# A change to a kernel

A Trainium2 kernel in raw Bass. Each change is traced through the code before it is run; then its result is given, and at the end why.

## The inputs

From the reference program:

~~~python
D_MODEL = 1024
BATCH = 1
SEQ = 512
DEPTH = 2
GRID_W = 64
CTX_LEN = 256
HEAD_DIM = 64
ATTN_W = D_MODEL // 2
N_Q_HEADS = ATTN_W // HEAD_DIM
N_KV_HEADS = max(1, N_Q_HEADS // 4)
GQA_GROUP = N_Q_HEADS // N_KV_HEADS
KV_W = N_KV_HEADS * HEAD_DIM
ROPE_AXIS_DIM = HEAD_DIM // 2
ROPE_THETA = 10000.0
Q_BLOCK = 128
FOURIER_W = D_MODEL // 4
FOURIER_GROUPS = 4
FOURIER_GROUP_DIM = FOURIER_W // FOURIER_GROUPS
HYENA_W = D_MODEL - ATTN_W - FOURIER_W
HYENA_BANDS = 16
HYENA_EMB = 1 + 2 * HYENA_BANDS
HYENA_FILTER_W = 64
HYENA_FAST_DECAY = 0.3
HYENA_SLOW_DECAY = 1.5
HYENA_TARGET = 1e-2
MIX_W = ATTN_W + FOURIER_W + HYENA_W
Q0 = 0
K0 = ATTN_W
V0 = K0 + KV_W
F0 = V0 + KV_W
H0 = F0 + FOURIER_W
IN_W = H0 + 3 * HYENA_W
D_FF = int(math.ceil(8 * D_MODEL / 3 / 128)) * 128
NORM_EPS = 1e-6
DEPTH_2 = 1
N_HEADS_DIL = D_MODEL // (2 * HEAD_DIM)
N_HEADS_NA = D_MODEL // (2 * HEAD_DIM)
WIDTH_DIL = N_HEADS_DIL * HEAD_DIM
WIDTH_NA = N_HEADS_NA * HEAD_DIM
NA_Q_ROWS = 4
def setup_inputs(seed=0):
    out = dict(first_inputs(seed))
    for name, value in second_inputs(seed + 1).items():
        if name != "x":
            out[name + "_2"] = value
    return out
def setup_inputs(seed=0):
    import zlib
    import numpy as np
    out = dict(_drawn_inputs(seed))
    spreads = {}
    factors = {'g_q': 8.0,
     'g_k': 8.0,
     'b_hy_conv': 7.871,
     'hy_b1': 2.955,
     'hy_fr1': 8.0,
     'hy_b2': 3.051,
     'hy_fr2': 8.0,
     'b_ffn_conv': 2.693,
     'g_out_dil_2': 3.976,
     'g_out_na_2': 4.962,
     'norm_ffn_g_2': 3.495,
     'b_group_2': 8.0,
     'b_router_2': 8.0,
     'norm_final_g_2': 2.915}
    for name, (base, spread) in spreads.items():
        noise = np.random.default_rng([zlib.crc32(name.encode()), seed]).standard_normal(out[name].shape)
        drawn = base * np.exp(spread * noise) if base else spread * noise
        out[name] = jnp.asarray(drawn.astype(out[name].dtype))
    for name, factor in factors.items():
        out[name] = (out[name] * factor).astype(out[name].dtype)
    return out
~~~

## The kernel

This version passes the check below. Parts that the changes do not touch are left out, as marked.

~~~python
import math
from contextlib import ExitStack
import numpy as np
import concourse.bass as bass
from concourse import mybir
F32 = mybir.dt.float32
F32R = mybir.dt.float32r
U32 = mybir.dt.uint32
ALU = mybir.AluOpType
ACT = mybir.ActivationFunctionType
AX_X = mybir.AxisListType.X
P = 128
D = 1024
KT = D // P
TX, TC = 512, 256
T = TX + TC
DEPTH = 2
HD = 64
NQT = 4
NHY = 6
FF = 2816
PAIRS = 11
CHUNKS = FF // P // PAIRS
NGRP, EPG, DEXP = 4, 4, 256
EPS = 1e-6
SCALE = HD ** -0.5
SLAB = KT * P
RING = 3
MOD_SLABS = DEPTH * 6 * KT
MOD_RING = 12
MOD_GROUP = 4
MOD0 = 16
# ... lines 33 to 35 left out
MOD_COLS = 32
IN_T, OUT_T = 14, KT
UP_T = 2 * PAIRS
FFN_SLABS = UP_T + PAIRS
# ... lines 40 to 43 left out
BLOCKS = TX // P + NGRP - 1
UNITS = BLOCKS * EPG
# ... lines 46 to 48 left out
MR, MS = 8, 10
ROW = D + 8
M_TOK, M_RMS, M_WT = D, D + 1, D + 2
# ... lines 52 to 61 stand in the diff
        S0 = L * LAYER_SLABS
        pairs += [(S0 + n, 1) for n in IN_PAIRS]
# ... lines 64 to 82 stand in the diff
V_LAYER = 288
V2 = DEPTH * V_LAYER
V2_MIX, V2_OUT, V2_FFN = V2, V2 + 8, V2 + 16
# ... lines 86 to 93 left out
def moe_order():
    order = [(0, j) for j in range(4)]
# ... lines 96 to 103 left out
def program(nc, dram, out):
# ... lines 105 to 107 left out
    def place(nbytes):
        o = at[0]
        at[0] += (nbytes + 31) // 32 * 32
        return o
    def sb(name, shape, off, dt=F32):
        return nc.alloc_sbuf_tensor_at(name, shape, dt, offset=off)
    X_O = place(KT * T * 4)
    WRAW_O = place(RING * SLAB * 4)
# ... lines 116 to 119 left out
    BIG = place(KT * T * 4 + 2 * PAIRS * T * 4)
    SCR = place(5 * T * 4)
    x = sb("x", [P, KT, T], X_O)
    wraw = sb("wraw", [P, RING, SLAB], WRAW_O)
# ... lines 124 to 130 left out
    ones = sb("ones", [P, P], place(P * 4))
# ... lines 132 to 137 left out
    cs = sb("cs", [P, KT, MOD_COLS], place(KT * MOD_COLS * 4))
    turned = sb("turned", [P, 8], place(32))
    consts = sb("consts", [P, 16], place(64))
    cconv = sb("cconv", [P, UP_T, 4], place(UP_T * 16))
    stat = sb("stat", [P, 4, 4], place(64))
    rnorm = sb("rnorm", [P, 2, 2], place(16))
    rcol = sb("rcol", [P, T // P], place(T // P * 4))
    goh = sb("goh", [P, TX // P, NGRP], place(64))
    slot_i = sb("slot_i", [P, TX // P], place(32), U32)
# ... lines 147 to 153 stand in the diff
    ACT_O = BIG + KT * T * 4
    ahi = sb("ahi", [P, PAIRS, T], ACT_O, F32R)
    alo = sb("alo", [P, PAIRS, T], ACT_O + PAIRS * T * 4, F32R)
# ... lines 157 to 168 left out
    pxh = sb("pxh", [P, NHY, T], BIG + 8 * T * 4)
# ... lines 170 to 248 left out
    def block_landed(b):
        return sem("blocks_in"), 16 * (BLOCK_ORDER.index(b) + 1)
    def token(b, c):
        return xs[:, b, c:c + 1] if b else meta0[:, c - D:c - D + 1]
    ps = nc.alloc_psum_tensor("ps", [P, 8, 512], F32)
# ... lines 254 to 257 left out
    def sem(*key):
        if key not in names:
            names[key] = nc.alloc_semaphore("_".join(map(str, key)))
        return names[key]
# ... lines 262 to 303 left out
    small_in = sem("small_in")
    def bank2(t):
# ... lines 306 to 311 stand in the diff
        return wlo[:, slot, k * P:(k + 1) * P]
    segs = {T: [(0, TX, 0), (TX, TC, 1)], TX: [(0, TX, 0)]}
# ... lines 314 to 329 left out
    def halves(L):
        hv, before = [], [0]
# ... lines 332 to 367 left out
    def in_ring(r):
        return raw[r % RING], 16 * (r // RING + 1)
# ... lines 370 to 383 left out
    def _(sp):
        sp.dma_start(cs[:, :, 0:2], c_d).then_inc(small_in, 16)
        sp.dma_start(consts[:, :], dram["consts"]).then_inc(small_in, 16)
        for t, name in ((ident, "ident"), (headones, "headones"), (rot, "rot")):
            sp.dma_start(t[:, :], dram[name]).then_inc(consts_in, 16)
        sp.dma_start(vec[:, :], dram["vec"]).then_inc(consts_in, 16)
        sp.dma_start(mod[:, :, :, :].rearrange("p l t s -> p (l t s)"), dram["bmod"]).then_inc(consts_in, 16)
        sp.dma_start(x[:, :, 0:TX], x_d).then_inc(consts_in, 16)
        sp.dma_start(x[:, :, TX:T], ctx_d).then_inc(consts_in, 16)
        def first_mod(n):
            sp.dma_start(mod0(n), dram["w_mod"][n, :, :]).then_inc(landed[n % MOD_RING], 16)
        def fetch(r):
            kind, n = RING_ORDER[r]
            sp.dma_start(wraw[:, r % RING, :], dram["w_all"][r, :, :]).then_inc(raw[r % RING], 16)
        def after(r):
# ... lines 399 to 406 stand in the diff
        fetch(1)
        for n in range(MOD0 // 2, MOD_RING):
            first_mod(n)
        for n in range(MOD_RING, MOD0):
            sp.wait_ge(landed[n % MOD_RING], 16)
            first_mod(n)
# ... lines 413 to 418 stand in the diff
            if h == 2:
                sp.wait_ge(lo_split, O2_SLAB + 2)
            elif h % 2 == 0:
                sp.wait_ge(sem("min_ready"), STEPS2 + 4 * h - 8)
            for a in range(2):
                half, src = table_half(h, a)
                sp.dma_start(table(h)[half, :], src).then_inc(sem("tab_in", h // 2 % 2), 16)
        sp.wait_ge(sem("exp_done"), STEPS2 + 4 * NH2)
# ... lines 427 to 429 left out
        sp.wait_ge(sem("s_ready"), STEPS2 + 4 * NH2)
        group = None
        for n, (u, j) in enumerate(M_ORDER):
# ... lines 433 to 437 left out
            if n >= MR:
                old = M_ORDER[n - MR]
                if old in M_DVE:
                    sp.wait_ge(ring_lo, M_DVE[old] + 1)
                else:
                    sp.wait_ge(pool_lo, M_POOL[old] + 1)
            if b < NGRP:
                src = dram["w_moe"][b, UNIT_SLABS * e + j, :, :]
            else:
                if j == 0 and e == 0:
                    if b == NGRP:
                        sp.wait_ge(sem("routed"), 3)
                    last_group = group
                    group = sp.value_load(gid_i[0:1, b - NGRP:b - NGRP + 1], min_val=0, max_val=NGRP - 1)
                g = last_group if j >= 4 and e == EPG - 1 and (u + 1, 0) in M_AT and M_AT[(u + 1, 0)] < n else group
                src = dram["w_moe"][bass.ds(g, 1), UNIT_SLABS * e + j, :, :].rearrange("a p n -> (a p) n")
# ... lines 454 to 461 stand in the diff
            add_after[L * LAYER_SLABS + IN_T + OUT_T + RING - 1] = (L, "postmix"), W
            add_after[(L + 1) * LAYER_SLABS + RING - 1] = (L, "postffn"), W
        for n in range(N_SLABS):
            slot = n % RING
            pool.wait_ge(hi_split, n + 1)
            pool.tensor_tensor(wlo[:, slot, :], wraw[:, AT_W[n] % RING, :], whi[:, slot, :].bitcast(F32),
# ... lines 468 to 477 left out
            if n in (IN_T + RING - 1, LAYER_SLABS + IN_T + RING - 1):
                pool.wait_ge(sem("o_ready"), UNITS0 * (n // LAYER_SLABS) + 1)
                pool.dma_start(hd5[:, :, :, :], dram["hyf512"]).then_inc(sem("hfwd_in"), 16)
                pool.dma_start(hi5[:, :, :, :], dram["hyi512"]).then_inc(sem("hfwd_in"), 16)
# ... lines 482 to 495 left out
                    m.then_inc(sem("osum_ready"), 1)
        pool.wait_ge(sem("router_in"), 16)
# ... lines 498 to 504 stand in the diff
            pool.tensor_tensor(mlo2[:, n % MS, :], mraw2[:, n % MR, :], mhi2[:, n % MS, :].bitcast(F32),
                               ALU.subtract).then_inc(pool_lo, 1)
        def fetch_block(n):
            b = BLOCK_ORDER[n]
            if n:
# ... lines 510 to 516 stand in the diff
            if n + 1 < BLOCKS:
                fetch_block(n + 1)
# ... lines 519 to 526 stand in the diff
            pe.wait_ge(lo_split, n + 1)
        def tile(n, t, bank, slot, rhs, width, first=False, behind=None):
            if not first:
# ... lines 530 to 551 left out
        def early_tile_end(bank, slot, rhs, width, ready, before):
            for c0, w, b in segs[width]:
                pe.wait_ge(ready, before + 2 * b + 2)
# ... lines 555 to 560 left out
        def first_tiles(n, t, n0, t0, rhs, widths, first, ready, before, between=None, behind=None):
# ... lines 562 to 565 left out
            for k in range(KT):
                if between is not None:
                    between(k)
                pe.wait_ge(ready, before + k + 1)
# ... lines 570 to 619 left out
        def turn_squares(key, width):
            w, _ = token_parts(width)
# ... lines 622 to 632 left out
        def spread(key, width):
            rd = rdiag[:, :, :].rearrange("p t n -> p (t n)")
            half = width // 2
            for z in range(2):
                pe.wait_ge(sem("rdiag_ready"), 2 * nth(key) + z + 1)
                for c0, w, b in segs[width]:
                    a, e = max(c0, z * half), min(c0 + w, z * half + half)
                    if a < e:
                        m = pe.matmul(ps[:, 6 + b, a - c0:e - c0], ones[:, :], rd[:, a:e], start=True, stop=True)
            m.then_inc(sem("r_ready"), 1)
        def mod_sums(src, q, bank, last, done):
            for z, slab in enumerate(src):
                for kk in range(2):
                    c = MOD_COLS * (2 * z + kk)
                    m = pe.matmul(ps[c:c + MOD_COLS, bank, :], cs[:, 4 * q + 2 * z + kk, :], slab[:, kk * 512:kk * 512 + 512],
# ... lines 648 to 654 stand in the diff
        def first_pair(p):
# ... lines 656 to 673 stand in the diff
        mod_turn(0, MOD_BANK[0])
        first_pair(3)
        summed_squares((0, "premix"), T, 0)
        mod_turn(1, MOD_BANK[1])
# ... lines 678 to 690 left out
        for L in range(DEPTH):
# ... lines 692 to 747 left out
            for s in range(IN_T):
# ... lines 749 to 759 left out
                if s in IN_PAIRS:
# ... lines 761 to 763 left out
                    mod_pair(MOD_GROUP * IN_G[L] + 2 * q, 6, IN_G[L] + q // 2)
                if s == IN_PAIRS[2] - 1:
                    mod_turn(IN_G[L], 6)
            for j in range(5):
                pe.wait_ge(acc_free, T0 + IN_T - 2 + j // 2)
                pe.wait_ge(sem("qn_ready"), 5 * L + j + 1)
                pe.matmul(ps[:, rot_bank(L, j), :], rot[:, :], pxq[:, IN_DST[j], 0:TX], start=True, stop=True)\
                  .then_inc(sem("rot_ready"), 1)
# ... lines 772 to 778 stand in the diff
                if tt >= 2:
                    pe.wait_ge(sem("fab_ready"), T // P * L + tt - 1)
# ... lines 781 to 787 left out
            hv, before = halves(L)
            shares = output_shares(L)
            N = len(steps)
            def scores(i):
                j, _, q0, k0, kts = steps[i][:5]
# ... lines 793 to 837 left out
            def transposed(i):
                pe.wait_ge(sem("p_scaled" if i % 2 else "p_ready"), STEPS0 * L // 2 + i // 2 + 1)
                for n in range(before[i], before[i + 1]):
                    _, bank, c0, c1 = hv[n]
# ... lines 842 to 846 left out
            def output(unit, b, parts, first, last):
                j, _, q0, k0, kts = steps[b][:5]
                ht = j + (NQT if k0 else 0)
                c0 = (q0 - k0) // HALF * HALF
                if first:
                    if ht >= 2 and c0 == 0:
                        pe.wait_ge(sem("attn_out"), 2 * NQT * L + ht - 1)
                    for bank in (4, 5):
                        pe.wait_ge(sem(PT_TAKEN[bank]), turned_nth(L, before[b + 1], bank))
# ... lines 856 to 873 left out
            def hy_pair(p):
                mod_pair(MOD_GROUP * HY_G + 2 * p, 3, HY_G + p // 2)
            def early_out(s):
                early_tile(S0 + IN_T + s, T0 + IN_T + s, bank2(T0 + IN_T + s), (S0 + IN_T + s) % RING, h_rhs,
                           T if L == 0 else TX)
            two = L == 0
# ... lines 880 to 886 stand in the diff
                    pe.wait_ge(sem("ut_ready"), T // P * L + tt - 1)
                for c in range(2):
                    m = pe.transpose(ps[:, tt % 2, c * P:c * P + P], pxh[:, 2 + c, folded(tt)], ident[:, :])
# ... lines 890 to 939 left out
            if two:
                pe.wait_ge(sem("hys_ready"), K0 + 3)
                pe.wait_ge(sem("mod_taken"), HY_G + 2)
# ... lines 943 to 947 left out
            for s in range(OUT_T):
# ... lines 949 to 955 left out
                if L == 0 and s in (3, 6):
                    mod_turn(OUT_G + s // 6, 6 + s // 6)
# ... lines 958 to 961 left out
            F0, G0 = S0 + IN_T + OUT_T, T0 + IN_T + OUT_T
            with pe.Fori(0, CHUNKS) as i:
                first_tiles(i * FFN_SLABS + F0, i * FFN_TILES + G0, F0, G0, h_rhs, [W, W], False,
# ... lines 965 to 976 stand in the diff
            spread((L, "postffn"), W)
        def late_rms(k):
# ... lines 979 to 996 left out
        pe.wait_ge(sem("qk_lo"), 5 * DEPTH + 16)
# ... lines 998 to 1217 left out
    def _(act):
        def split(n):
            if n < N_SLABS:
                act.wait_ge(*in_ring(AT_W[n]))
                if n >= RING:
                    act.wait_ge(slab_done, n - 2)
                act.activation(whi[:, n % RING, :], wraw[:, AT_W[n] % RING, :], ACT.Copy).then_inc(hi_split, 1)
        def split_in(i, step, n):
            landing, count = in_ring(AT_W[n])
            act.wait_ge(landing, i * (16 * step // RING) + count)
            act.wait_ge(slab_done, i * FFN_SLABS + (n - 2))
            act.activation(whi[:, n % RING, :], wraw[:, AT_W[n] % RING, :], ACT.Copy).then_inc(hi_split, 1)
# ... lines 1230 to 1232 left out
        def norm_stats(key, width, post):
# ... lines 1234 to 1240 left out
            w, _ = token_parts(width)
            act.activation(nrow[:, 0:w], ps[:, 2, 0:w], ACT.Copy).then_inc(sem("sq_ready"), 1)
# ... lines 1243 to 1249 left out
        def unnormed(key, width, ready, before, gain, bank):
            for k in range(KT):
                act.wait_ge(ready, before + k + 1)
                act.activation(hhi[:, k, 0:width], x[:, k, 0:width], ACT.Copy, scale=gain(k)).then_inc(sem("full_ready"), 1)
# ... lines 1254 to 1257 left out
            w, _ = token_parts(width)
            act.activation(nrow[:, 0:w], ps[:, bank, 0:w], ACT.Copy).then_inc(sem("sq_ready"), 1)
# ... lines 1260 to 1263 left out
        def norm_apply(key, width, afn, bfn, between=None):
            for k in range(KT):
# ... lines 1266 to 1268 left out
                act.activation(nfull[:, k % 2, 0:TX], nt[:, k % 2, 0:TX], ACT.Identity, bias=bfn(k, 0), scale=afn(k, 0))
                for c0, w, b in segs[width]:
                    m = act.activation(hhi[:, k, c0:c0 + w], nt[:, k % 2, c0:c0 + w], ACT.Identity,
                                       bias=bfn(k, b), scale=afn(k, b))
                m.then_inc(sem("full_ready"), 1)
# ... lines 1274 to 1283 stand in the diff
            if k >= 2:
                act.wait_ge(sem("ysq_used"), k - 1)
            act.activation(ysq[:, k % 2, :], x[:, k, :], ACT.Square).then_inc(sem("ysq_ready"), 1)
        act.wait_ge(sem("mod_used"), 2)
        act.activation(mrow[:, :], ps[:, MOD_BANK[0], :], ACT.Copy).then_inc(sem("mod_rows"), 1)
        summed_rms((0, "premix"), T)
        rows(1, MOD_BANK[1])
# ... lines 1291 to 1300 left out
        for L in range(DEPTH):
# ... lines 1302 to 1308 left out
            act.dma_start(cosx[:, :, :], dram["rope"]).then_inc(sem("rope_in"), 16)
            act.dma_start(fl5[:, :, :, :], dram["four512"]).then_inc(sem("ftab_in"), 16)
            act.dma_start(wfo[:, :, :], dram["w_four"][L]).then_inc(sem("ftab_in"), 16)
            act.dma_start(fch[:, :], dram["fourch"]).then_inc(sem("ftab_in"), 16)
            if L == 0:
                act.dma_start(fl2[:, :, :, :], dram["four256"]).then_inc(sem("ftab_in"), 16)
                act.dma_start(slots_d, dram["slot_rows"]).then_inc(sem("router_in"), 16)
# ... lines 1316 to 1322 left out
            def filter_tables():
                act.dma_start(hw3[0:64, :], dram["hy_w3"][L]).then_inc(sem("hfil_in"), 16)
                act.dma_start(hw12[0:33, 0:64], dram["hy_w1"][L]).then_inc(sem("hfil_in"), 16)
                act.dma_start(hw12[0:64, 64:128], dram["hy_w2"][L]).then_inc(sem("hfil_in"), 16)
                act.dma_start(hdel[:, :], dram["deltas"]).then_inc(sem("hfil_in"), 16)
                act.dma_start(hz[0][0:33, :], dram["z512"]).then_inc(sem("hfil_in"), 16)
                if L == 0:
                    act.dma_start(hz[1][0:33, :], dram["z256"]).then_inc(sem("hfil_in"), 16)
# ... lines 1331 to 1341 left out
            for s in range(IN_T):
# ... lines 1343 to 1356 left out
                if s < 6:
# ... lines 1358 to 1361 left out
                    act.activation(pxq[:, IN_DST[s], 0:w], src, ACT.Copy).then_inc(acc_free, 1)
                elif s < 8:
                    act.activation(pxf[:, s - 6, 0:w], src, ACT.Copy).then_inc(acc_free, 1)
# ... lines 1365 to 1379 left out
            for tt in range(ntt):
                act.wait_ge(sem("fst1"), T // P * L + tt + 1)
                act.activation(fab[:, tt, :], ps[:, 6 + tt % 2, :], ACT.Copy).then_inc(sem("fab_ready"), 1)
# ... lines 1383 to 1389 left out
            hv, before = halves(L)
# ... lines 1391 to 1393 left out
            def exponentials(i):
# ... lines 1395 to 1398 left out
                act.activation(pr[:, i % 4, 0:nk], psf[:, 1024 * (i % 2):1024 * (i % 2) + nk], ACT.Exp,
                               bias=stat[:, i % 4, 0:1], scale=-1.0, accum_out=stat[:, i % 4, 1:2])\
# ... lines 1401 to 1425 left out
            for o in range(2):
                for s, c0, nt_ in fseg:
# ... lines 1428 to 1430 left out
                    act.activation(hhi[:, 4 + o, c0:c0 + w], ps[:, 6 + o, 0:w] if s == 0 else ps[:, 5 - o, 0:w],
                                   ACT.Copy).then_inc(sem("four_hi"), 1)
            exponentials(2)
            exponentials(3)
            def transposed_in(i):
                at = steps[i][5]
                for n in range(before[i], before[i + 1]):
                    _, bank, c0, c1 = hv[n]
# ... lines 1439 to 1446 left out
            for i in range(2, max(shares) + 1, 2):
# ... lines 1448 to 1456 left out
                for z in (i, i + 1):
                    if z in shares and shares[z][4] and steps[shares[z][1]][7]:
                        j, _, q0, k0 = steps[shares[z][1]][:4]
# ... lines 1460 to 1470 left out
            if two:
                act.wait_ge(sem("t_ready"), HALVES0)
                act.dma_start(hd2[:, :, :, :], dram["hyf256"]).then_inc(sem("hinv_in"), 16)
                act.dma_start(hin2[:, :, :, :], dram["hyi256"]).then_inc(sem("hinv_in"), 16)
            for tt in range(ntt):
                act.wait_ge(sem("ut_done"), T // P * L + tt + 1)
                act.activation(hut[:, tt, :], ps[:, tt % 2, 0:256], ACT.Copy).then_inc(sem("ut_ready"), 1)
            def filter_in(f):
# ... lines 1479 to 1483 left out
                act.activation(hraw[:, f % 2, 1, :], ps[:, bank + 1, :], ACT.Copy).then_inc(sem("hraw_ready"), 1)
            def signal_in(f):
# ... lines 1486 to 1488 left out
                act.activation(hodd[f % 2][:, :], ps[:, (0, 6, 0)[f] + 1, :], ACT.Copy).then_inc(sem("hu_odd"), 1)
# ... lines 1490 to 1506 left out
            for s in range(OUT_T):
# ... lines 1508 to 1515 left out
                act.activation(y[:, s, 0:W], psf[:, b * 512:b * 512 + W], ACT.Copy).then_inc(acc_free, 1)
# ... lines 1517 to 1525 left out
            F0, G0 = S0 + IN_T + OUT_T, T0 + IN_T + OUT_T
            with act.Fori(0, CHUNKS) as i:
                act.wait_ge(sem("ysq_ready"), i * KT + KT * ffn_nth(L))
                act.activation(consts[:, 15:16], zero_c, ACT.Silu)
                for p in range(PAIRS):
                    for z in range(2):
                        s = 2 * p + z
                        b = bank2(G0 + s)
                        act.wait_ge(slab_done, i * FFN_SLABS + (F0 + s + 1))
                        if p == 0:
                            split_in(i, FFN_STEP[L], F0 + s + RING)
                        if s == 0:
                            act.wait_ge(sem("cconv_ready"), i + (L * CHUNKS + 1))
                        act.activation(up[:, p % 2, z, 0:W], psf[:, b * 512:b * 512 + W], ACT.Identity,
# ... lines 1540 to 1550 stand in the diff
                    elif L:
                        act.wait_ge(sem("act_ready"), i * PAIRS + (L * CHUNKS * PAIRS))
                    act.activation(sil[:, 0:W], up[:, p % 2, 0, 0:W], ACT.Silu).then_inc(sem("silu_done"), 1)
                    act.wait_ge(sem("prod_ready"), i * PAIRS + (L * CHUNKS * PAIRS + p + 1))
                    act.activation(ahi[:, p, 0:W], sil[:, 0:W], ACT.Copy).then_inc(sem("ahi_ready"), 1)
                for o in range(KT):
# ... lines 1557 to 1560 left out
                    act.wait_ge(acc_free, i * FFN_TILES + (G0 + UP_T + o + 1))
# ... lines 1562 to 1568 left out
        act.activation(rkept[:, :], rbc[:, 0:TX], ACT.Copy).then_inc(sem("r_kept"), 1)
# ... lines 1570 to 1573 left out
        for s in range(IN2_T):
# ... lines 1575 to 1577 left out
            if s == 4:
                act.dma_start(below[:, :], dram["below"]).then_inc(sem("tables_in"), 16)
                act.dma_start(namask[:, :], dram["namask"]).then_inc(sem("tables_in"), 16)
# ... lines 1581 to 1617 left out
        act.activation(ss[:, 0, 0:8], ps[:, 5, 0:8], ACT.Sqrt, bias=eps_c, scale=1.0 / 512).then_inc(sem("ostd_ready"), 1)
        act.dma_start(wgr[:, :, :], dram["wgr"]).then_inc(sem("router_in"), 16)
        act.dma_start(bgr[:, :], dram["bgr"]).then_inc(sem("router_in"), 16)
        act.dma_start(rc[:, :], dram["rconst"]).then_inc(sem("router_in"), 16)
        act.dma_start(iota[:, :], dram["iota"]).then_inc(sem("router_in"), 16)
# ... lines 1623 to 1639 left out
        def hi2(u, j):
# ... lines 1641 to 1644 left out
            act.activation(mhi2[:, m % MS, :], mraw2[:, n % MR, :], ACT.Copy).then_inc(ring_hi, 1)
# ... lines 1646 to 1654 left out
        act.dma_start(gfin[:, :], dram["gfin"]).then_inc(sem("tables_in"), 16)
# ... lines 1656 to 1671 left out
        def y_squares(b):
            act.wait_ge(sem("y_taken"), b + 1)
            act.activation(junk[:, :], xs[:, b, 0:D], ACT.Square, accum_out=ss[:, 0, b:b + 1]).then_inc(sem("ss_done"), 1)
# ... lines 1675 to 1700 left out
    def _(dve):
# ... lines 1702 to 1712 left out
        def add_squares(k, before, width):
            dve.wait_ge(sem("ysq_ready"), before + (k + 1))
# ... lines 1715 to 1742 left out
        def post_norm(key, L, gate, width, low=None):
# ... lines 1744 to 1768 left out
                                             ALU.mult, ALU.add)
            return m
        modf = mod[:, :, :, :].rearrange("p l t s -> p (l t s)")
# ... lines 1772 to 1778 stand in the diff
            dve.drain()
            dve.tensor_tensor(modf[:, part], modf[:, part], turned[:, :], ALU.add)
            dve.drain()
        def mod_columns(group):
            return slice(8 * group, 8 * group + 8)
        def gains(L, q, k0=0, k1=KT):
# ... lines 1785 to 1799 left out
        for L in range(DEPTH):
# ... lines 1801 to 1897 left out
            for j in range(5):
                w = in_width(L, j)
                dve.wait_ge(sem("qk_hi"), 5 * L + j + 1)
                dve.scalar_tensor_tensor(hlo[:, QK_H[j], 0:w], pxq[:, IN_DST[j], 0:w], -SCALE if j else 1.0,
                                         hhi[:, QK_H[j], 0:w].bitcast(F32), ALU.mult, ALU.subtract)\
# ... lines 1903 to 1910 stand in the diff
                dve.tensor_scalar(hub[:, c, 0:W], pxh[:, 2 + c, 0:W], vec[:, bv:bv + 1], None, ALU.mult)
            if L == 0:
# ... lines 1913 to 1915 left out
            hv, before = halves(L)
# ... lines 1917 to 1951 left out
            def transposed_in(i):
                at = steps[i][5]
                for n in range(before[i], before[i + 1]):
                    _, bank, c0, c1 = hv[n]
# ... lines 1956 to 1963 left out
            for i in range(2, max(shares) + 1, 2):
# ... lines 1965 to 1976 left out
                for z in (i, i + 1):
                    if z in shares and shares[z][4] and steps[shares[z][1]][7]:
                        j, _, q0, k0 = steps[shares[z][1]][:4]
# ... lines 1980 to 2008 left out
            for s, c0, nt_ in hsegs[L]:
                w = nt_ * P
                for c in range(2):
                    dst = hub[:, c, c0:c0 + w]
                    dve.wait_ge(sem("hy_ready"), 2 * seg_nth(L, s) + c + 1)
                    pairs = dst.rearrange("p (i two) -> p two i", two=2)
# ... lines 2015 to 2017 left out
                    dve.tensor_tensor(dst, dst, pxh[:, c, c0:c0 + w], ALU.mult).then_inc(sem("hyf"), 1)
# ... lines 2019 to 2024 left out
            for s in range(OUT_T - 1):
                add_squares(s, KT * mix_nth(L), W)
                if L == 0 and s in (3, 6):
                    bias(OUT_G + s // 6, 6 + s // 6, mod_columns(OUT_G + s // 6))
            dve.drain().then_inc(sem("ysum_ready"), 1)
            gains(L, 3 if L else 2)
# ... lines 2031 to 2036 stand in the diff
                                  vec[:, bass.ds(i * (UP_T * 4) + (V0 + V_FFC), UP_T * 4)], 1.0, None, ALU.mult)\
                   .then_inc(sem("cconv_ready"), 1)
                dve.drain()
                B = L * CHUNKS * PAIRS
                for p in range(PAIRS):
                    for z in range(2):
                        s = 2 * p + z
                        dve.wait_ge(sem("up_mid"), i * UP_T + (2 * B + s + 1))
                        shifts(up[:, p % 2, z, :], bank2(G0 + s), W, cconv[:, s, 0:1], cconv[:, s, 2:3])\
# ... lines 2046 to 2051 stand in the diff
                       .then_inc(sem("prod_ready"), 1)
# ... lines 2053 to 2064 stand in the diff
                    else:
                        dve.wait_ge(slab_done, i * FFN_SLABS + (F0 + FFN_SLABS))
                    dve.tensor_tensor(y[:, o, 0:W], y[:, o, 0:W], psf[:, b * 512:b * 512 + W], ALU.add)\
# ... lines 2068 to 2081 left out
        def qk_low(s):
            dve.wait_ge(sem("qk_hi"), 5 * DEPTH + 8 * (s // 12) + s % 12 + 1)
# ... lines 2084 to 2118 left out
        for i in range(PAIRS2 + 2):
# ... lines 2120 to 2144 left out
            if q == 2 and i < PAIRS2:
                dve.wait_ge(sem("vt_done"), DEPTH + p + 1)
# ... lines 2147 to 2232 left out
        before = ps[:, 2, 0:16].rearrange("p (t g) -> p t g", g=NGRP)
# ... lines 2234 to 2364 left out
def shape_constants():
# ... lines 2366 to 2374 left out
    row, col = (tok // 64).astype(f), (tok % 64).astype(f)
# ... lines 2376 to 2391 left out
    for L in (TX, TC):
# ... lines 2393 to 2402 left out
    for s, L in ((0, TX), (1, TC)):
# ... lines 2404 to 2424 left out
    rows = np.zeros((BLOCKS * P, ROW))
# ... lines 2426 to 2428 left out
def slab(w):
# ... lines 2430 to 2436 left out
def cols(v):
    return v.reshape(-1, P).T
def layout(a):
# ... lines 2440 to 2443 left out
    w_mod = a["w_mod"].reshape(DEPTH, 4, 2, P, 12, 512).transpose(0, 4, 1, 3, 2, 5).reshape(MOD_SLABS, P, SLAB)
    o["w_mod"] = w_mod[:MOD0].reshape(MOD0_GROUPS, MOD_GROUP, P, SLAB)[list(MOD_PART)].reshape(MOD0, P, SLAB)
    order = np.concatenate([np.r_[j * HD:(j + 1) * HD, (j + NQT) * HD:(j + NQT + 1) * HD] for j in range(NQT)])
    parts, vec = [], np.zeros((P, N_VEC), np.float32)
    for L in range(DEPTH):
# ... lines 2449 to 2468 left out
    o["bmod"] = np.repeat(np.concatenate([cols(a["b_mod"][L]) for L in range(DEPTH)], 1), 2, axis=1)
    w = a["w_in_2"][0]
    parts += [slabs(w), a["w_out_2"][0].reshape(KT, P, D)]
    gu = np.concatenate([a["w_gate_2"][0], a["w_up_2"][0]], 2).reshape(NGRP, EPG, 4, 2, P, 512)
    dn = a["w_down_2"][0].reshape(NGRP, EPG, 2, P, D)
    o["w_moe"] = np.concatenate([gu.transpose(0, 1, 2, 4, 3, 5).reshape(NGRP, EPG, 4, P, D), dn], 2)\
# ... lines 2475 to 2481 stand in the diff
    vec[:, V2_FFN:V2_FFN + KT] = cols(a["norm_ffn_g_2"][0])
    o["vec"] = vec
    o["w_four"] = a["w_fourier"].reshape(DEPTH, 2, P, 256).transpose(0, 2, 1, 3)
    for n in ("hy_w1", "hy_w2", "hy_w3"):
        o[n] = a[n]
    o["wgr"] = np.concatenate([a["w_group_2"][0], a["w_router_2"][0]], 1).reshape(KT, P, 20).transpose(1, 0, 2)
    o["bgr"] = np.broadcast_to(np.concatenate([a["b_group_2"][0], a["b_router_2"][0]]), (P, 20))
# ... lines 2489 to 2491 left out
def kernel(**inputs):
# ... lines 2493 to 2496 left out
    dram = {n: nc.dram_tensor(f"in_{n}", a.shape, F32, kind="ExternalInput").ap() for n, a in arrays.items()}
# ... lines 2498 to 2501 left out
~~~

## The check

Each version is built for the chip and then run in the instruction-level simulator with its race detector on. The run must end, and the outputs must be finite and agree with the reference within bounds. A version can fail by a data race, a semaphore race, a deadlock, NaN or inf, wrong values, a read of memory that it has not written, or a refusal by the build. The simulator fills memory that was never written with NaN and refuses most reads of bytes that still belong to an earlier tile. The race detector takes semaphore waits and drains, with what follows from them, as order. Queue order serves between TensorE's matmuls and transposes, except in the row-tile case below; on another engine it does not order a compute instruction's write after an earlier compute instruction's read, whatever the distance. It also counts as data races, when nothing orders them, two engines on one PSUM bank and 32-partition quadrant, reads included; two matmuls from different row tiles of one tiling mode into one bank and quadrant; and two Pool instructions in which different Q7 cores both read or both write the same 16 partitions, the cores being counted from each operand's start partition. A wait on an engine's compute instruction covers its earlier compute instructions. Most reads of SBUF or PSUM bytes last written under another tensor's name are refused, padding included.

## Change 1, to the kernel above

~~~diff
--- before.py
+++ after.py
@@ -52,10 +52,14 @@
 B2_SLAB = DEPTH * LAYER_SLABS
 B2_TILE = DEPTH * LAYER_TILES
 N_SLABS = B2_SLAB + IN2_T + OUT_T
-UP_GROUPS = 6
+COL_GROUPS = 12
+COL_K = 4
+COL_W = D // COL_K
+COL_SLABS = COL_GROUPS * COL_K
+COL_CHUNK = COL_SLABS // CHUNKS
+COL_UP, COL_DOWN = tuple(s for s in range(2, 18) if s != 14), tuple(range(COL_CHUNK - 15))
 IN_PAIRS, HY_PAIRS, OUT_PAIRS = (6, 8, 10, 12), 4, (0, 2, 4, 5)
-UP_PAIRS = tuple(2 + 3 * q + z for q in range(UP_GROUPS) for z in range(2))
-IN_G, HY_G, OUT_G, UP_G = (4, 22), 6, 8, 10
+IN_G, HY_G, OUT_G, COL_G = (4, 22), 6, 8, 10
 def ring_order():
     pairs = []
     for L in range(DEPTH):
@@ -64,19 +68,22 @@
         if L == 0:
             F0 = S0 + IN_T + OUT_T
             pairs += [(S0 + IN_T, HY_PAIRS)] + [(S0 + IN_T + n, 1) for n in OUT_PAIRS]
-            pairs += [(F0 + c * FFN_SLABS + n, 1) for c in range(CHUNKS) for n in UP_PAIRS]
-    behind, f = {}, MOD0
+            cols = [F0 + c * FFN_SLABS + n for c in range(CHUNKS) for n in COL_UP + tuple(UP_T + q for q in COL_DOWN)]
+    rows = [f for f in range(MOD0, MOD_SLABS) if not 0 <= f - MOD_GROUP * COL_G < COL_SLABS]
+    behind = {}
     for n, count in pairs:
-        behind.setdefault(n + 2, []).extend(range(f, f + 2 * count))
-        f += 2 * count
+        behind.setdefault(n + 2, []).extend(("m", rows.pop(0)) for _ in range(2 * count))
+    for f, n in enumerate(cols):
+        behind.setdefault(n + 2, []).append(("c", f))
     order = []
     for n in range(N_SLABS):
         order.append(("w", n))
-        order += [("m", f) for f in behind.get(n, [])]
+        order += behind.get(n, [])
     return order
 RING_ORDER = ring_order()
 AT_W = {n: r for r, (kind, n) in enumerate(RING_ORDER) if kind == "w"}
 AT_M = {n: r for r, (kind, n) in enumerate(RING_ORDER) if kind == "m"}
+AT_C = {n: r for r, (kind, n) in enumerate(RING_ORDER) if kind == "c"}
 FFN_STEP = [AT_W[L * LAYER_SLABS + IN_T + OUT_T + FFN_SLABS] - AT_W[L * LAYER_SLABS + IN_T + OUT_T] for L in range(DEPTH)]
 NH2 = 16
 V_GPM, V_GQM, V_GPF, V_GQF, V_GQ, V_GK, V_HYC, V_FFC, V_HYB, V_BMOD, V_MLP = 0, 8, 16, 24, 32, 33, 34, 58, 234, 236, 284
@@ -147,7 +154,9 @@
     gid_i = sb("gid_i", [1, 4], place(32), U32)
     tok_i = sb("tok_i", [P, BLOCKS], place(32), U32)
     ss = sb("ss", [P, 2, 8], place(64))
-    mrow = sb("mrow", [P, MOD_GROUP * P], place(MOD_GROUP * P * 4))
+    MROW_O = place(MOD_GROUP * P * 4)
+    mrow = sb("mrow", [P, MOD_GROUP * P], MROW_O)
+    crow = sb("crow", [P, 2, COL_W], MROW_O)
     assert at[0] <= nc.sbuf_usable_end, at[0]
     eps_c, zero_c = consts[:, 0:1], consts[:, 1:2]
     y = sb("y", [P, KT, T], BIG)
@@ -306,6 +315,10 @@
         return 2 * (t % 3)
     def rot_bank(L, j):
         return bank2(L * LAYER_TILES + IN_T - 3 + j // 2) + j % 2
+    def group_nth(g):
+        return g if g < COL_G else g - COL_GROUPS
+    def pairs_done(f):
+        return 2 * group_nth(f // MOD_GROUP) + f % MOD_GROUP // 2 + 1
     def wh(slot, k):
         return whi[:, slot, k * P:(k + 1) * P]
     def wl(slot, k):
@@ -399,8 +412,14 @@
             kind, n = RING_ORDER[r - RING]
             if kind == "w":
                 sp.wait_ge(lo_split, n + 1)
+            elif kind == "m":
+                sp.wait_ge(sem("mod_used"), pairs_done(n))
             else:
-                sp.wait_ge(sem("mod_used"), n // 2 + 1)
+                sp.wait_ge(sem("col_used"), n + 1)
+                if (n + 1) % COL_GROUPS == 0 and n + 1 < COL_SLABS:
+                    columns_of_c((n + 1) // COL_GROUPS)
+        def columns_of_c(q):
+            sp.dma_start(crow[:, :, :], dram["crow"][q, :, :, :]).then_inc(sem("crow_in"), 16)
         for n in range(MOD0 // 2):
             first_mod(n)
         fetch(0)
@@ -413,6 +432,9 @@
         fetch(2)
         LAST = OUT_T - RING
         for r in range(RING, len(RING_ORDER) - LAST):
+            if r == AT_C[0]:
+                sp.wait_ge(sem("mod_turned"), COL_G)
+                columns_of_c(0)
             after(r)
             fetch(r)
         for h in range(2, NH2):
@@ -454,8 +476,8 @@
             sp.dma_start(mraw2[:, n % MR, :], src).then_inc(landed[n % MR], 16)
     @block.gpsimd
     def _(pool):
-        pool.memset(ones[:, :], 1.0).then_inc(sem("ones_set"), 1)
-        pool.memset(cs[:, :, 2:MOD_COLS], 0.0).then_inc(sem("ones_set"), 1)
+        pool.memset(ones[:, :], 1.0).then_inc(sem("cs_ready"), 1)
+        pool.memset(cs[:, :, 2:MOD_COLS], 0.0).then_inc(sem("cs_ready"), 1)
         add_after = {}
         for L in range(DEPTH):
             W = T if L == 0 else TX
@@ -498,7 +520,7 @@
         pool.wait_ge(sem("routed"), 5)
         for tt in range(TX // P):
             pool.indirect_dma_start(slots_d, bass.IndirectOffsetOnAxis(slot_i[:, tt:tt + 1], 0), xrow[:, tt, :], None)\
-                .then_inc(sem("rows_placed"), 16)
+                .then_inc(sem("scattered"), 16)
         def mlo(u, j):
             n = M_AT[(u, j)]
             pool.wait_ge(ring_hi, n + 1)
@@ -510,7 +532,7 @@
                 pool.wait_ge(sem("blocks_in"), 16 * n)
             pool.dma_start(xs[:, b, :], slots_d[b * P:b * P + P, :]).then_inc(sem("blocks_in"), 16)
         mlo(*list(M_POOL)[0])
-        pool.wait_ge(sem("rows_placed"), 16 * (TX // P))
+        pool.wait_ge(sem("scattered"), 16 * (TX // P))
         fetch_block(0)
         for n, (u, j) in enumerate(list(M_POOL)[1:]):
             mlo(u, j)
@@ -519,8 +541,8 @@
         for b in range(BLOCKS):
             pool.wait_ge(sem("y_final"), b + 1)
             pool.indirect_dma_start(out, bass.IndirectOffsetOnAxis(tok_i[:, b:b + 1], 0), xs[:, b, 0:D], None)\
-                .then_inc(sem("stored"), 16)
-        pool.wait_ge(sem("stored"), 16 * BLOCKS)
+                .then_inc(sem("scattered"), 16)
+        pool.wait_ge(sem("scattered"), 16 * (TX // P + BLOCKS))
     @block.tensor
     def _(pe):
         def slab_ready(n):
@@ -648,7 +670,7 @@
                                   start=not last, stop=last)
             m.then_inc(sem("mod_used"), 1)
         def mod_turn(group, bank):
-            pe.wait_ge(sem("mod_rows"), group + 1)
+            pe.wait_ge(sem("mod_rows"), group_nth(group) + 1)
             for j in range(MOD_GROUP):
                 m = pe.transpose(ps[:, bank, j * P:j * P + P], mrow[:, j * P:j * P + P], ident[:, :])
             m.then_inc(sem("mod_turned"), 1)
@@ -656,18 +678,16 @@
             for n in (2 * p, 2 * p + 1):
                 pe.wait_ge(landed[n % MOD_RING], 16 * (n // MOD_RING + 1))
             mod_sums([mod0(2 * p), mod0(2 * p + 1)], p % 2, MOD_BANK[p // 2], p % 2 == 1, p + 1)
-        def mod_pair(f, bank, before, i=0, step=0):
+        def mod_pair(f, bank, before):
             if f % MOD_GROUP == 0:
-                pe.wait_ge(sem("mod_taken"), before)
+                pe.wait_ge(sem("mod_taken"), group_nth(before))
             src = []
             for n in (f, f + 1):
-                landing, count = in_ring(AT_M[n])
-                pe.wait_ge(landing, i * (16 * step // RING) + count)
+                pe.wait_ge(*in_ring(AT_M[n]))
                 src.append(wraw[:, AT_M[n] % RING, :])
             mod_sums(src, f // 2 % 2, bank, f // 2 % 2 == 1, f // 2 + 1)
         pe.wait_ge(small_in, 32)
-        pe.wait_ge(sem("c_silu"), 1)
-        pe.wait_ge(sem("ones_set"), 2)
+        pe.wait_ge(sem("cs_ready"), 3)
         for p in range(3):
             first_pair(p)
         pe.wait_ge(consts_in, 16 * N_CONST)
@@ -772,7 +792,7 @@
             fseg = hsegs[L]
             ntt = 6 if L == 0 else 4
             pe.wait_ge(sem("ftab_in"), 16 * (4 if L == 0 else 7))
-            pe.wait_ge(sem("mod_taken"), IN_G[L] + 2)
+            pe.wait_ge(sem("mod_taken"), group_nth(IN_G[L]) + 2)
             for tt in range(ntt):
                 if tt == 1:
                     pe.wait_ge(sem("hnorm_taken"), 2 if L == 0 else 3)
@@ -880,7 +900,6 @@
             K0 = fold_nth(L, 0)
             if two:
                 hy_pair(0)
-            pe.wait_ge(sem("u_ready"), L + 1)
             pe.wait_ge(sem("exp_done"), STEPS0 * L + N)
             for tt in range(ntt):
                 if tt >= 2:
@@ -965,12 +984,6 @@
                             sem("h_ready"), KT * pre_nth((L, "preffn")))
                 for s in range(2, UP_T):
                     tile(i * FFN_SLABS + (F0 + s), i * FFN_TILES + (G0 + s), bank2(G0 + s), (F0 + s) % RING, h_rhs, W)
-                    if L == 0 and s in UP_PAIRS:
-                        q = UP_PAIRS.index(s)
-                        mod_pair(MOD_GROUP * UP_G + 2 * q, 6 + q // 2 % 2, i * UP_GROUPS + (UP_G - 1 + q // 2), i, FFN_STEP[0])
-                    if L == 0 and s - 1 in UP_PAIRS[1::2]:
-                        q = (s - 4) // 3
-                        mod_turn(i * UP_GROUPS + (UP_G + q), 6 + q % 2)
                 down(i * FFN_SLABS + (F0 + UP_T), i * FFN_TILES + (G0 + UP_T), F0 + UP_T, G0 + UP_T,
                      lambda k: (ahi[:, k, :], alo[:, k, :]), W, i * PAIRS + L * CHUNKS * PAIRS)
             summed_squares((L, "postffn"), W, ffn_nth(L) + CHUNKS - 1)
@@ -1274,10 +1287,10 @@
                 if between is not None:
                     between(k)
         act.wait_ge(small_in, 32)
-        act.activation(cs[:, :, 0:2], cs[:, :, 0:2], ACT.Silu).then_inc(sem("c_silu"), 1)
+        act.activation(cs[:, :, 0:2], cs[:, :, 0:2], ACT.Silu).then_inc(sem("cs_ready"), 1)
         def rows(group, bank):
-            act.wait_ge(sem("mod_used"), 2 * group + 2)
-            act.wait_ge(sem("mod_turned"), group)
+            act.wait_ge(sem("mod_used"), 2 * group_nth(group) + 2)
+            act.wait_ge(sem("mod_turned"), group_nth(group))
             act.activation(mrow[:, :], ps[:, bank, :], ACT.Copy).then_inc(sem("mod_rows"), 1)
         act.wait_ge(consts_in, 16 * N_CONST)
         for k in range(KT):
@@ -1540,11 +1553,9 @@
                                        bias=cconv[:, s, 3:4], scale=cconv[:, s, 1:2]).then_inc(sem("up_mid"), 1)
                         if p:
                             split_in(i, FFN_STEP[L], F0 + s + RING)
-                        if L == 0 and s in UP_PAIRS[1::2]:
-                            q = UP_PAIRS.index(s) // 2
-                            act.wait_ge(sem("mod_used"), i * (2 * UP_GROUPS) + (2 * (UP_G + q) + 2))
-                            act.wait_ge(sem("mod_turned"), i * UP_GROUPS + (UP_G + q))
-                            act.activation(mrow[:, :], ps[:, 6 + q % 2, :], ACT.Copy).then_inc(sem("mod_rows"), 1)
+                        if L == 0 and s in (1, COL_UP[COL_GROUPS - 1] + 1):
+                            act.wait_ge(sem("crow_in"), i * 32 + (16 if s == 1 else 32))
+                            act.activation(crow[:, :, :], crow[:, :, :], ACT.Silu).then_inc(sem("crow_ready"), 1)
                     act.wait_ge(sem("gate_ready"), i * PAIRS + (L * CHUNKS * PAIRS + p + 1))
                     if p:
                         act.wait_ge(sem("act_ready"), i * PAIRS + (L * CHUNKS * PAIRS + p))
@@ -1772,7 +1783,7 @@
         def mods(L, a, b):
             return (lambda k, s: mv[:, L, a, k, s:s + 1]), (lambda k, s: mod[:, L, b * KT + k, s:s + 1])
         def bias(group, bank, part):
-            dve.wait_ge(sem("mod_turned"), group + 1)
+            dve.wait_ge(sem("mod_turned"), group_nth(group) + 1)
             dve.tensor_reduce(turned[:, :].rearrange("p (j s) -> p j s", j=MOD_GROUP),
                               ps[:, bank, :].rearrange("p (j c q) -> p j q c", j=MOD_GROUP, c=4)[:, :, 0:2, :], AX_X, ALU.add)\
                .then_inc(sem("mod_taken"), 1)
@@ -1903,8 +1914,7 @@
                    .then_inc(sem("qk_lo"), 1)
             W = T if L == 0 else TX
             for c in range(2):
-                m = dve.tensor_tensor(pxh[:, 2 + c, 0:W], pxh[:, 2 + c, 0:W], pxh[:, 4 + c, 0:W], ALU.mult)
-            m.then_inc(sem("u_ready"), 1)
+                dve.tensor_tensor(pxh[:, 2 + c, 0:W], pxh[:, 2 + c, 0:W], pxh[:, 4 + c, 0:W], ALU.mult)
             dve.drain()
             for c in range(2):
                 bv = V0 + V_HYB + c
@@ -2031,6 +2041,21 @@
             post_norm((L, "postmix"), L, 1, W)
             norm_dve((L, "preffn"), x, W, *mods(L, 2, 3))
             F0, G0 = S0 + IN_T + OUT_T, T0 + IN_T + OUT_T
+            def mod_columns_of_c(i, n):
+                landing, count = in_ring(AT_C[n])
+                dve.drain()
+                dve.wait_ge(landing, i * (16 * FFN_STEP[0] // RING) + count)
+                if n % COL_GROUPS == 0:
+                    dve.wait_ge(sem("crow_ready"), i * 2 + (n // COL_GROUPS + 1))
+                slab = wraw[:, AT_C[n] % RING, :].rearrange("p (j k) -> p j k", j=MOD_GROUP)
+                for j in range(MOD_GROUP):
+                    if j == 2:
+                        dve.drain()
+                    for s in range(2):
+                        c = 8 * (COL_G + n % COL_GROUPS) + 2 * j + s
+                        m = dve.tensor_tensor_reduce(ps[:, 6 + j % 2, s * COL_W:(s + 1) * COL_W], slab[:, j, :], crow[:, s, :],
+                                                     1.0, modf[:, c:c + 1], ALU.mult, ALU.add, modf[:, c:c + 1])
+                m.then_inc(sem("col_used"), 1)
             with dve.Fori(0, CHUNKS) as i:
                 dve.wait_ge(acc_free, i * FFN_TILES + G0)
                 dve.tensor_scalar(cconv[:, :, :].rearrange("p t v -> p (t v)"),
@@ -2046,6 +2071,8 @@
                             .then_inc(acc_free, 1)
                         if z == 0:
                             dve.drain().then_inc(sem("gate_ready"), 1)
+                        if L == 0 and s in COL_UP:
+                            mod_columns_of_c(i, COL_UP.index(s))
                     dve.drain()
                     dve.wait_ge(sem("silu_done"), i * PAIRS + (B + p + 1))
                     dve.tensor_tensor(sil[:, 0:W], sil[:, 0:W], up[:, p % 2, 1, 0:W], ALU.mult)\
@@ -2053,12 +2080,11 @@
                     dve.wait_ge(sem("ahi_ready"), i * PAIRS + (B + p + 1))
                     dve.tensor_tensor(alo[:, p, 0:W], sil[:, 0:W], ahi[:, p, 0:W].bitcast(F32), ALU.subtract)\
                        .then_inc(sem("act_ready"), 1)
-                    if L == 0 and p in (2, 3, 5, 6, 8, 9):
-                        q = (2, 3, 5, 6, 8, 9).index(p)
-                        bias(i * UP_GROUPS + (UP_G + q), 6 + q % 2,
-                             bass.ds(i * (8 * UP_GROUPS) + 8 * (UP_G + q), 8))
                 dve.wait_ge(sem("y_clear"), L + 1)
                 for o in range(KT):
+                    if L == 0:
+                        for q in range(len(COL_DOWN) * o // KT, len(COL_DOWN) * (o + 1) // KT):
+                            mod_columns_of_c(i, len(COL_UP) + q)
                     b = bank2(G0 + UP_T + o)
                     if o < KT - 1:
                         dve.wait_ge(down_ready, i * (KT - 1) + (L * CHUNKS * (KT - 1) + o + 1))
@@ -2475,7 +2501,12 @@
         .reshape(NGRP, EPG * UNIT_SLABS, P, D)
     o["gfin"] = np.broadcast_to(a["norm_final_g_2"], (P, D))
     w_all = np.concatenate(parts)
-    o["w_all"] = np.stack([w_all[n] if kind == "w" else w_mod[n] for kind, n in RING_ORDER])
+    wc = a["w_mod"].reshape(DEPTH, COL_K, COL_W, 12, MOD_GROUP, P).transpose(1, 0, 3, 5, 4, 2)
+    wc = wc.reshape(COL_K, DEPTH * 12, P, SLAB)[:, COL_G:COL_G + COL_GROUPS].reshape(COL_SLABS, P, SLAB)
+    source = {"w": w_all, "m": w_mod, "c": wc}
+    o["w_all"] = np.stack([source[kind][n] for kind, n in RING_ORDER])
+    c2 = np.stack([a["c"][0], a["c_ctx"]]).reshape(2, COL_K, COL_W).transpose(1, 0, 2)
+    o["crow"] = np.broadcast_to(c2[:, None], (COL_K, P, 2, COL_W))
     vec[:, V2_MIX:V2_MIX + KT] = cols(a["norm_mix_g_2"][0])
     vec[:, V2_OUT:V2_OUT + 4] = cols(a["g_out_dil_2"][0])
     vec[:, V2_OUT + 4:V2_OUT + 8] = cols(a["g_out_na_2"][0])
~~~

### Trace

1. Hunks in order.
   - Constants: `COL_GROUPS=12`, `COL_K=4`, `COL_W=256`, `COL_SLABS=48`. `CHUNKS=22//11=2`, so `COL_CHUNK=24`. `COL_UP` has 15 entries, `COL_DOWN` 9.
   - `ring_order`: a third kind "c"; `rows` feeds "m"; new `AT_C`.
   - SBUF: `crow` [P,2,256] laid on `mrow`'s 2048 bytes.
   - `group_nth` and `pairs_done` renumber the mod counts.
   - SP: `after` for "c" waits `col_used`; `columns_of_c` loads `crow`.
   - Pool: `ones_set` becomes `cs_ready`, as does ACT's `c_silu`; `rows_placed` and `stored` become `scattered`.
   - PE: mod work leaves the FFN loop; the `u_ready` wait goes.
   - ACT: Silu on `crow` at s=1 and s=14; FFN copies to `mrow` go.
   - DVE: `mod_columns_of_c`, writing banks 6 and 7 and `modf`; the `u_ready` increment and the FFN `bias` go.
   - Host: `wc` and `crow` arrays.

2. Ring order. `rows` is 16..39 and 88..95, 32 entries. The pairs demand 8 (IN, L=0) + 8 (HY) + 8 (OUT) + 8 (IN, L=1) = 32, so `pop(0)` empties the list exactly. IN_G[1]=22 gives f=88, the next row after 39. Per chunk the FFN has 33 slabs and 24 columns, a step of 57; 57%3=0, and 16*57//3=304 per semaphore. The c entries fall behind slabs 4..19 (without 16) and 24..32, all inside one chunk, so chunk 1 repeats the pattern and `i * (16 * FFN_STEP[0] // RING) + count` is right for both trips.

3. Counts of the old mod path. Groups 0..9 and then 22, 23 remain; `group_nth(22)=10`. `pairs_done(88)=2*10+0+1=21`, matching the 21st `mod_used`. `rows(22)` waits 22 and `mod_turned` 10; `bias(22)` waits 11; the Fourier wait is `group_nth(22)+2=12`. `mod_pair(90,..)` skips the wait since 90%4=2; for f=92, `before=23` gives 11. All agree.

4. Can the up part of the ring deadlock? The order is slab s+2, c(s), slab s+3, c(s+1), slab s+4. Slab s+4 needs c(s) used, which DVE does after `shifts` of s. That needs slab s done and split, both earlier. Fetching c(s) needs `lo_split` of slab s+1, split by ACT at step s-2. No cycle.

5. The second `crow` load. c11 belongs to s=13. The tail is slab 15, c11, 16, 17, c12, so `AT_C[11]+3` is c12. There SP waits `col_used` 12 and issues q=1. ACT at s=14 waits `crow_in` 32. DVE reaches c11 after `up_mid` of s=13, which ACT issued before s=14; slabs 16 and 17 depend on c10 and slab 15. SP therefore gets there while ACT stands still. For q=2, `AT_C[23]+3` is slab 35, and ACT at s=1 of chunk 1 waits 48, after c23 is used at o=7 of chunk 0. q=0 is issued at `AT_C[0]`, behind slab F0+4, with F0+1's low split as the only ring need. All three complete.

6. Down part. DVE takes q=o for o=0..6, then 7 and 8 at o=7. The order is 22, 23, 24, c0, 25, c1, 26, ..., 32, c8. Fetching c0 needs slab 22 split (at s=19); c1 needs 24 (s=21); cq for q of at least 1 needs slab 23+q. The packing of the down slabs is left out, but with eight 768-wide outputs and six banks it must be output by output: output o ends at down slab 1, 2, 4, 5, 6, 8, 9, 10. Slab 26+q waits for cq. Output 2 needs slab 26, hence c0, used at o=0; output 7 needs slab 32, hence c6, used at o=6. The splits c needs (down index q+1) are no later than those its own output needs. The exact ACT splits in that loop are left out; on this packing nothing circles.

7. Are `crow` and `mrow` ordered, and is any name stale? Before q=0, SP waits `mod_turned` 10, so PE has read group 9 from `mrow`. The DMA writes all 512 floats under `crow`, and ACT and DVE read `crow`. Each reload follows `col_used`, which follows DVE's wait for `crow_ready` and so ACT's in-place Silu. In layer 1 ACT rewrites all of `mrow` before PE reads it; ACT has by then waited `acc_free` of DVE adds issued after c47.

8. DVE hazards. The call opens with `dve.drain()`. j=0,1 write banks 6 and 7 in four separate 256-column pieces; j=2,3 reuse them after a second drain. The eight `modf` columns are distinct. The next pass over a column is 12 calls later, drains between. `col_used` sits on the last instruction and covers the earlier reads of `wraw`. The readers after the loop come behind lines left out; the post-norm depends on sums returned by PE and ACT, a semaphore path from DVE after c47.

9. Banks 6 and 7 against other engines. FFN tiles use `bank2`, 0, 2 or 4 with a neighbour, never 6. PE mod traffic there is gone from the loop. Earlier PE and ACT use of 6 and 7 (mod groups 8 and 9, `spread` of preffn) precedes h_ready, which precedes DVE's first `up_mid`. The later `spread` waits `rdiag_ready`, downstream of the FFN adds.

10. Operand legality. `tensor_tensor_reduce` takes two SBUF inputs, both from partition 0, and writes fp32 to PSUM. The Trainium skill's PSUM page allows VectorE 4-byte writes there and limits only PSUM inputs to one. The pointer initial and the accumulator output are the same [P,1] cell; the initial holds `bmod`, or the running sum. The skill does not say anything of this instruction's argument order.

11. Values. `wc` is indexed k*12+g with layout [p, j, k]; DVE uses n%12 for g and n//12 for k. In chunk 1, n stands for n+24, so the residue is unchanged and `crow` q=2,3 supplies k=2,3. Column 8g+2j+s matches `turned`'s (j s). Groups 10, 11 (the layer-0 gate) and 12..21 (layer 1) are first needed after the loop.

12. Removed `u_ready`. PE transposes `pxh[:, 2 + c]` after `exp_done` reaches STEPS0*L+N. ACT's last Exp takes its bias from `stat`, the row extremum of scores. That reduction stands on DVE after the product, since the steps' code follows it. A wait on a compute instruction covers its engine's earlier compute instructions, so the product is ordered. The ACT wait line itself is left out.

13. Merged semaphores. `cs_ready` reaches 3 only with both memsets and the Silu. `scattered` reaches 64 only with the four row scatters, before any output scatter; the last wait asks for all of them. Neither threshold can be met early by a subset.

14. Weighing. Most counts, the up part of the ring and the order of `crow` close on printed lines. The riskiest new access is the `crow` DMA over `mrow`, closed by `sp.wait_ge(sem("mod_turned"), COL_G)` and by `col_used` on each reload. What is left is the unseen ACT split lines and the reduce's operand form. The forecast is a pass.

Verdict before the run: it passes the check (chance of passing: 77 in 100).

### Result

The version passed the check. It also gave the right result on a Trainium2 chip.

## Why change 1 passed

A near version failed with a data race:

~~~text
RaceCondition: Single-core race (core 0)
WRITE(ps) without proper synchronization with prior op WRITE(ps) which is DVE instruction #476, but this WRITE is only synchronized with DVE instructions through #475.
Prior Instruction I-16560 : DVE TENSOR_TENSOR_REDUCE wait:S[crow_ready]>=R[DVE_tmp_16557] out=[dt.float32@ps_set+3072:[[4096, 128], [1, 256]], dt.float32@mod_62_set+80:[[192, 128], [1, 1]]] in=[dt.float32@wraw_50_set:[[3072, 128], [1, 256]], dt.float32@crow_77_set:[[512, 128], [1, 256]], dt.float32@mod_62_set+80:[[192, 128], [1, 1]], 1] isa_opcode=174 verify=True op_name=TENSOR_TENSOR_REDUCE rd1_en=True subdim=0 shape=CustomDveShape.TTSS imm2=0.0 row=1 perf_max=0 stateful=False 
[cut]
~~~

From that version to this one:

~~~diff
--- before.py
+++ after.py
@@ -2044,4 +2044,5 @@
             def mod_columns_of_c(i, n):
                 landing, count = in_ring(AT_C[n])
+                dve.drain()
                 dve.wait_ge(landing, i * (16 * FFN_STEP[0] // RING) + count)
                 if n % COL_GROUPS == 0:
@@ -2049,8 +2050,10 @@
                 slab = wraw[:, AT_C[n] % RING, :].rearrange("p (j k) -> p j k", j=MOD_GROUP)
                 for j in range(MOD_GROUP):
+                    if j == 2:
+                        dve.drain()
                     for s in range(2):
                         c = 8 * (COL_G + n % COL_GROUPS) + 2 * j + s
-                        m = dve.tensor_tensor_reduce(ps[:, 6 + s, 0:COL_W], slab[:, j, :], crow[:, s, :], 1.0,
-                                                     modf[:, c:c + 1], ALU.mult, ALU.add, modf[:, c:c + 1])
+                        m = dve.tensor_tensor_reduce(ps[:, 6 + j % 2, s * COL_W:(s + 1) * COL_W], slab[:, j, :], crow[:, s, :],
+                                                     1.0, modf[:, c:c + 1], ALU.mult, ALU.add, modf[:, c:c + 1])
                 m.then_inc(sem("col_used"), 1)
             with dve.Fori(0, CHUNKS) as i:
~~~

The riskiest place is the PSUM that `mod_columns_of_c` writes only as a by-product. A call issues eight `tensor_tensor_reduce` instructions on DVE, each writing a product of 256 columns. Banks 6 and 7 hold only four such pieces, so j=2 and 3 write again where j=0 and 1 wrote.

The check's text decides it: the detector takes semaphore waits and drains, with what follows from them, as order, and between compute instructions it gives queue order only to TensorE's matmuls and transposes, the row-tile case apart. `ps[:, 6 + j % 2, s * COL_W:(s + 1) * COL_W]` keeps the first four writes apart. `if j == 2:` with `dve.drain()` orders the reuse, and the `dve.drain()` at the head of the call orders it against the previous call, as when q=7 and q=8 run together at o=7.

The near version wrote `ps[:, 6 + s, 0:COL_W]` for every j, with neither drain. Its message names I-16560: `ps_set+3072` is 6*512, bank 6 column 0, and `mod_62_set+80` is 8*10, so j=0, s=0 of a call with n%12=0, which fits its `crow_ready` wait. The later write is cut; likely it is j=1, s=0, at the same address. It is synchronized only through DVE #475, and the prior is #476.

The trace in hindsight. The forecast was right. Step 8 decided it: it names the opening drain, the four separate pieces and the second drain before reuse. The near version had none of the three and raced on a rewritten slice; its run does not show that each of them alone is needed. Recounted: 32 "m" rows, a step of 57, 304 per semaphore, `mod_used` 21 and 22, and the ring neighbours. Step 5 walks three `crow` loads; the code issues four, the last when c35 is used, by the same lines.

Step 6's down packing was a guess. Steps 6, 8, 9 and 12 lean on left-out lines (down splits, later readers, earlier users of banks 6 and 7, score reductions). The pass settles those doubts for the check, and step 10's operand form. The chip run gave the right result too.

To carry over. When a VectorE reduction also writes an unused full-size product to PSUM, list the output slice of every repeat in the loop and across calls. Any slice written again on that engine needs a drain or a semaphore wait in between for this check.
